# A change to a kernel

A Trainium2 kernel in raw Bass. Each change is traced through the code before it is run; then its result is given, and at the end why.

## The inputs

From the reference program:

~~~python
D_MODEL = 2048
BATCH = 1
SEQ = 256
DEPTH = 1
N_MEM = 256
BRANCH_W = 1024
N_BRANCH = 3
CHUNK = 128
SG_GROUPS = 8
SG_GROUP_W = BRANCH_W // SG_GROUPS
SSM_GROUP_W = 16
SSM_GROUPS = BRANCH_W // SSM_GROUP_W
SSM_STATE = 64
XA_HEADS = 4
XA_HEAD_DIM = BRANCH_W // XA_HEADS
N_IN = 7 * BRANCH_W + N_BRANCH * D_MODEL
EPS = 1e-6
DT_MIN = 1e-3
DT_MAX = 1e-1
EIG_CLIP = 1e-4
N_MIXERS = 2
GRID_W = 64
N_HEADS = 16
HEAD_DIM = D_MODEL // N_HEADS
WIN_H_MAX = 8
WIN_W = 16
CONV_WIDTH = 31
D_FF = 4 * D_MODEL
N_CONV_LAYERS = (DEPTH + N_MIXERS - 1) // N_MIXERS
N_NA_LAYERS = DEPTH // N_MIXERS
NORM_EPS = 1e-5
_drawn_inputs = setup_inputs
def setup_inputs(seed=0):
    out = dict(first_inputs(seed))
    for name, value in second_inputs(seed + 1).items():
        if name != "x":
            out[name + "_2"] = value
    return out
def setup_inputs(seed=0):
    import zlib
    import numpy as np
    out = dict(_drawn_inputs(seed))
    spreads = {}
    factors = {'mem_norm_g': 8.0,
     'sg_ln_g': 18.998,
     'sg_ln_b': 64.0,
     'ssm_a_re': 64.0,
     'ssm_a_im': 27.88,
     'ssm_log_dt': 28.112,
     'ssm_b_re': 38.296,
     'ssm_b_im': 38.296,
     'ssm_c_re': 37.992,
     'ssm_c_im': 38.536,
     'glu_w': 16.614,
     'glu_b': 64.0,
     'norm_mix_g_2': 6.061,
     'norm_ffn_g_2': 3.997,
     'final_norm_g_2': 7.809,
     'conv_b_pw1_2': 6.134,
     'conv_b_dw_2': 10.161,
     'conv_ln_g_2': 5.571,
     'conv_ln_b_2': 6.591,
     'conv_b_pw2_2': 4.078,
     'sg_b': 3.342}
    for name, (base, spread) in spreads.items():
        noise = np.random.default_rng([zlib.crc32(name.encode()), seed]).standard_normal(out[name].shape)
        drawn = base * np.exp(spread * noise) if base else spread * noise
        out[name] = __import__('jax').numpy.asarray(drawn.astype(out[name].dtype))
    for name, factor in factors.items():
        out[name] = (out[name] * factor).astype(out[name].dtype)
    return out
~~~

## The kernel

This version passes the check below. Parts that the changes do not touch are left out, as marked.

~~~python
import math
from contextlib import ExitStack
import numpy as np
import concourse.bass as bass
from concourse import mybir
F32 = mybir.dt.float32
F32R = mybir.dt.float32r
I32 = mybir.dt.int32
ALU = mybir.AluOpType
ACT = mybir.ActivationFunctionType
AX = mybir.AxisListType.X
T = 256
KB = 256
RAW, WN = 3, 4
CH = 1024
MAGIC = 12582912.0
C_OFF = {}
_n = 0
for _name, _w in (("pre", 16), ("memg", 16), ("post", 16), ("glub", 8), ("d", 8), ("mix", 16), ("ffn", 16),
                  ("fin", 16), ("bpw1", 32), ("bdw", 16), ("lng", 16), ("lnb", 16), ("bpw2", 16),
                  ("glng", 8), ("glnb", 8), ("wdw", 496), ("are", 32), ("aim", 32), ("ldt", 32), ("iota", 16)):
    C_OFF[_name] = (_n, _w)
    _n += _w
NCONST = _n
class Queue:
    def __init__(self, name, sem):
        self.name, self.sem, self.n, self.ops = name, sem, 0, []
    def do(self, fn, *waits):
        self.n += 1
        self.ops.append((waits, fn, (self.sem, 1)))
        return (self.sem, self.n)
    def dma(self, fn, sem, value, *waits):
        self.ops.append((waits, fn, (sem, 16)))
        return (sem, value)
    def plain(self, fn):
        self.ops.append(((), fn, None))
    def only_wait(self, *waits):
        self.ops.append((waits, None, None))
    def emit(self, eng):
        seen = {}
        def need(tok):
            sem, v = tok
            if seen.get(id(sem), 0) < v:
                eng.wait_ge(sem, v)
                seen[id(sem)] = v
        for waits, fn, inc in self.ops:
            for w in flat(waits):
                need(w)
            if fn is not None:
                ins = fn(eng, need)
                if inc is not None:
                    ins.then_inc(*inc)
def flat(x):
    if x is None:
        return
    if isinstance(x, list) or (isinstance(x, tuple) and (not x or isinstance(x[0], (tuple, list)) or x[0] is None)):
        for y in x:
            yield from flat(y)
    else:
        yield x
class Slots:
    def __init__(self, aps):
        self.aps, self.free, self.i = aps, [[] for _ in aps], -1
    def next(self):
        for _ in self.aps:
            self.i = (self.i + 1) % len(self.aps)
            if self.free[self.i] is not None:
                break
        free = self.free[self.i]
        assert free is not None
        self.free[self.i] = None
        return self.i, self.aps[self.i], free
class Pair:
    def __init__(self, both, n):
        self.hi, self.lo, self.tok = both[:, 0:n, :], both[:, n:2 * n, :], [None] * n
        self.both = both.rearrange("p (h n) t -> p h n t", h=2)
def hybrid(nc, a, out):
    with ExitStack() as ctx:
        _build(nc, a, out, ctx)
def _build(nc, a, out, ctx):
    def sem(name):
        return ctx.enter_context(nc.semaphore(name))
    ctx.enter_context(nc.sbuf_tensor("arena", [128, 212800 // 4], F32))
    base = 16512
    def at(name, off, n, dt=F32):
        return nc.alloc_sbuf_tensor_at(name, [128, n], dt, offset=base + off)[:, :]
# ... lines 87 to 99 left out
    def tiles(name, off, n, dt=F32):
        return at(name, off, n * T, dt).rearrange("p (n t) -> p n t", t=T)
# ... lines 102 to 104 left out
    Mf = tiles("Mf", o_M, 16)
# ... lines 106 to 116 left out
    Bs = at("Bs", o_F + 16 * K1, 2048).rearrange("p (r t n) -> p r t n", r=2, t=8)
    Cs = at("Cs", o_F + 24 * K1, 2048).rearrange("p (r k n) -> p r k n", r=2, k=32)
    tab = at("tab", o_F + 32 * K1, 2048).rearrange("p (s w k n) -> p s w k n", s=2, w=2, k=32)
    sq0 = tiles("sq0", o_YB, 16)
# ... lines 121 to 131 left out
    sgw = at("sgw", o_F, 1024).rearrange("p (g t) -> p g t", g=8)
    sgb = at("sgb", o_F + 4 * K1, 1024).rearrange("p (g t) -> p g t", g=8)
    qT = tiles("qT", o_X, 8)
    KT = tiles("KT", o_X + 8 * K1, 8)
    vn = at("vn", o_M, 2048).rearrange("p (c n) -> p c n", c=2)
    zb = tiles("zb", o_M + 8 * K1, 8)
# ... lines 138 to 144 left out
    bank = [ctx.enter_context(nc.psum_tensor(f"bank{i}", [128, 512], F32))[:, :] for i in range(8)]
    bfree = [[] for _ in range(8)]
# ... lines 147 to 150 left out
    sp = Queue("sp", sem("s_sp"))
    s_raw = [sem(f"s_raw{i}") for i in range(RAW)]
    def load(q, name, pairs, *waits):
        s = sem("s_" + name)
        for dst, src in pairs:
            tok = q.dma(lambda e, n, dst=dst, src=src: e.dma_start(dst, src), s, 16 * len(pairs), *waits)
        return tok
    def cv(name, i=0):
        off = C_OFF[name][0] + i
        return cst[:, off:off + 1]
    def cvs(name):
        off, w = C_OFF[name]
        return cst[:, off:off + w]
    def A(dst, src, func, *w, **kw):
        return act.do(lambda e, n: e.activation(dst, src, func, **kw), *w)
    def TT(dst, x, y, op, *w, q=None):
        return (q or dve).do(lambda e, n: e.tensor_tensor(dst, x, y, op), *w)
    def TS(dst, x, s1, s2, op0, op1, *w):
        if s2 is None:
            return dve.do(lambda e, n: e.tensor_scalar(dst, x, s1, None, op0), *w)
        return dve.do(lambda e, n: e.tensor_scalar(dst, x, s1, s2, op0, op1), *w)
    def STT(dst, x, s, y, op0, op1, *w):
        return dve.do(lambda e, n: e.scalar_tensor_tensor(dst, x, s, y, op0, op1), *w)
    def split(src, pair, t0, nt, waits, scale=None):
        hi, lo = pair.hi[:, t0:t0 + nt, :], pair.lo[:, t0:t0 + nt, :]
        kw = {} if scale is None else {"scale": scale}
        ta = A(hi, src, ACT.Copy, waits, **kw)
        if scale is None:
            td = TT(lo, src, hi.bitcast(F32), ALU.subtract, ta)
        else:
            td = STT(lo, src, scale, hi.bitcast(F32), ALU.mult, ALU.subtract, ta)
        for t in range(t0, t0 + nt):
            pair.tok[t] = [ta, td]
        return [ta, td]
    def comb(bk, done, dst, *w, scale=None):
        kw = {} if scale is None else {"scale": scale}
        ka = A(dst, bk[:, T:2 * T], ACT.Copy, done, *w, **kw)
        if scale is None:
            kd = TT(dst, dst, bk[:, 0:T], ALU.add, ka)
        else:
            kd = STT(dst, bk[:, 0:T], scale, dst, ALU.mult, ALU.add, ka)
        return kd, [ka, kd]
    chunks = []
    jobs = []
    def job(kind, w, idx, nch, acts, then):
        group((kind, w, idx, nch, acts, then))
    def group(*members, hooks={}):
        jobs.append(([(kind, nch, acts, then) for kind, w, idx, nch, acts, then in members], hooks))
        for c in range(members[0][3]):
            for kind, w, idx, nch, acts, then in members:
                chunks.append(w[idx, c, :, :])
# ... lines 202 to 205 left out
    state = {"split": 0, "dma": 0, "declared": False}
    def dma_chunk():
        c = state["dma"]
        if state["declared"] and c >= len(chunks):
            return
        s = c % RAW
        waits = [] if c < RAW else split_tok[c - RAW]
        dma_tok[c] = sp.dma(lambda e, n, c=c, s=s: e.dma_start(raw[:, s, :], chunks[c]),
                            s_raw[s], 16 * (c // RAW + 1), waits)
        state["dma"] += 1
    def split_chunk():
        c = state["split"]
        if c >= len(chunks):
            return
        r, s = c % RAW, c % WN
        free = pe_tok[c - WN] if c >= WN else None
        ta = A(wh[:, s, :], raw[:, r, :], ACT.Copy, dma_tok[c], free)
        on = pool if c in pool_chunks else dve
        td = TT(wl[:, s, :], raw[:, r, :], wh[:, s, :].bitcast(F32), ALU.subtract, dma_tok[c], ta, free, q=on)
        split_tok[c] = [ta, td]
        state["split"] += 1
        dma_chunk()
# ... lines 228 to 258 left out
    background = []
    def step():
        for g in list(background):
            try:
                next(g)
            except StopIteration:
                background.remove(g)
    def drain():
        while background:
            step()
    def run_jobs():
        c = 0
        b = 0
        for entry in jobs:
            if callable(entry):
                entry()
                continue
            members, hooks = entry
            bs = []
            for m in members:
                n = 2 if m[0] == "M" else 1
                bs.append([(b + x) % 4 for x in range(n)])
                b += n
            units = [(i, m) for i in range(members[0][1]) for m in range(len(members))]
            for u, (i, m) in enumerate(units):
                kind, nch, acts, then = members[m]
                while state["split"] < min(c + WN, len(chunks)):
                    split_chunk()
                s = c % WN
                first, last = i == 0, i == nch - 1
                waits = [split_tok[c]] + ([bfree[x] for x in bs[m]] if first else [])
                if kind != "M":
                    dst = bank[bs[m][0]]
                    pe_tok[c] = pe.do(lambda e, n, s=s, k0=8 * i, acts=acts, dst=dst, f=first, l=last, w=kind == "W":
                                      mm_tile(e, n, s, k0, acts, dst, f, l, w), *waits)
                else:
                    dsts = [bank[x] for x in bs[m]]
                    pe_tok[c] = pe.do(lambda e, n, s=s, k0=2 * i, acts=acts, dsts=dsts, f=first, l=last:
                                      mm_rows(e, n, s, k0, acts, dsts, f, l), *waits)
                c += 1
                if last:
                    if c < len(chunks) and state["split"] <= c + WN - 1:
                        split_chunk()
                    done = pe_tok[c - 1]
                    if kind == "T":
                        bfree[bs[m][0]] = then(bank[bs[m][0]][:, 0:T], done)
                    elif kind == "W":
                        bfree[bs[m][0]] = then(bank[bs[m][0]], done)
                    else:
                        for x, f in zip(bs[m], then([bank[x] for x in bs[m]], done)):
                            bfree[x] = f
                step()
                if u in hooks:
                    hooks[u]()
# ... lines 313 to 317 left out
    dma_chunk()
    t_x.append(x_load(sp, 2))
    dma_chunk()
    t_x.append(x_load(sp, 3))
    t_c = load(sp, "cst", [(cst[:, 16:NCONST], a["cst"][:, 16:NCONST])])
    t_ones = dve.do(lambda e, n: e.memset(ones, 1.0 / 2048))
    t_i0 = pool.do(lambda e, n: e.memset(ident, 0.0))
    t_id = pool.do(lambda e, n: e.affine_select(out=ident, in_=ident, compare_op=ALU.not_equal, fill=1.0, base=0,
                                                pattern=[[-1, 128]], channel_multiplier=1), t_i0)
    def tree(buf, n, w):
        tok = w
        while n > 1:
            n //= 2
            tok = TT(buf[:, 0:n, :], buf[:, 0:n, :], buf[:, n:2 * n, :], ALU.add, tok)
        return tok
    def mean_of(src, w, bk=7):
        return pe.do(lambda e, n: e.matmul(bank[bk][:, 0:T], ones, src, start=True, stop=True), w, t_ones, bfree[bk])
    def rstd_of(src, dst, eps, w, wd, bk=7, tm=None):
        tm = tm or mean_of(src, w, bk)
        te = TS(dst, bank[bk][:, 0:T], eps, None, ALU.add, None, tm, wd)
        bfree[bk] = [te]
        ts_ = A(dst, dst, ACT.Sqrt, te)
        return dve.do(lambda e, n: e.reciprocal(dst, dst), ts_)
    hp = Pair(Hr, 16)
    mp = Pair(Yr[:, 0:32, :], 16)
    hp0 = Pair(Yr[:, 0:32, :], 16)
    r_x, r_mem = Pb[1], Pb[0]
    def start_x():
        sq = []
        for i in range(4):
            for t in range(4 * i, 4 * i + 4):
                ka = A(hp0.hi[:, t, :], Xf[:, t, :], ACT.Copy, t_x[i], t_c0, scale=cv("pre", t))
                kd = STT(hp0.lo[:, t, :], Xf[:, t, :], cv("pre", t), hp0.hi[:, t, :].bitcast(F32), ALU.mult,
                         ALU.subtract, ka)
                hp0.tok[t] = [ka, kd]
            if i < 3:
                split_chunk()
        for i in range(4):
            sq.append(A(sq0[:, 4 * i:4 * i + 4, :], Xf[:, 4 * i:4 * i + 4, :], ACT.Square, t_x[i]))
        state["x_sum"] = tree(sq0, 16, sq)
    def scaled(buf, gname, rs, tr, pair, free=None):
        for t0 in range(0, 16, 2):
            tk = [STT(buf[:, t, :], buf[:, t, :], cv(gname, t), rs, ALU.mult, ALU.mult, tr, t_c)
                  for t in range(t0, t0 + 2)]
            split(buf[:, t0:t0 + 2, :], pair, t0, 2, [tk, free])
            yield
    def early():
        yield
        yield
        tr = rstd_of(sq0[:, 0, :], r_x, 1e-6, state["x_sum"], None)
        state["rx"] = tr
        t_mem = load(sp, "mem", [(Mf[:, :, :], a["memT"])])
        yield from scaled(Xf, "pre", r_x, tr, hp)
        t_BC = load(sp, "bc", [(Bs[:, :, :, :], a["BT"]), (Cs[:, :, :, :], a["CT"])])
        t_sg = load(sp, "sg", [(sgw[:, :, :], a["sgw"]), (sgb[:, :, :], a["sgb"])])
        state["bc"], state["sg"] = t_BC, t_sg
        state["x_done"] = [hp.tok[15], hp0.tok]
        sq = []
        for i in range(4):
            sq.append(A(sq0[:, 4 * i:4 * i + 4, :], Mf[:, 4 * i:4 * i + 4, :], ACT.Square, t_mem, tr))
            yield
        k = tree(sq0, 16, sq)
        yield
        tr = rstd_of(sq0[:, 0, :], r_mem, 1e-6, k, None)
        state["sq_done"] = tr
        background.append(s5_all())
        while "bx_done" not in state:
            yield
        yield from scaled(Mf, "memg", r_mem, tr, mp, state["bx_done"])
        state["mem_done"] = mp.tok[15]
    def s5_all():
        yield from s5_setup()
        yield from s5_main()
        yield from s5_gelu()
    TWO_PI = 2 * math.pi
    c1 = 6.28125
    c2 = float(np.float32(math.floor((TWO_PI - c1) * 2 ** 20) / 2 ** 20))
    c3 = float(np.float32(TWO_PI - c1 - c2))
    def reduce_angle(x, t, w):
        k = TS(t, x, 1 / TWO_PI, MAGIC, ALU.mult, ALU.add, w)
        k = TS(t, t, -MAGIC, None, ALU.add, None, k)
        yield
        for c in (c1, c2, c3):
            k = STT(x, t, -c, x, ALU.mult, ALU.add, k)
        yield
        return k
    def vexp(dst, x, t1, t2, w):
        k = TS(x, x, 88.7, -103.9, ALU.min, ALU.max, w)
        k = TS(t1, x, 1 / math.log(2), MAGIC, ALU.mult, ALU.add, k)
        k = TS(t1, t1, -MAGIC, None, ALU.add, None, k)
        yield
        k = STT(x, t1, -0.693359375, x, ALU.mult, ALU.add, k)
        k = STT(x, t1, 2.12194440e-4, x, ALU.mult, ALU.add, k)
        k2 = TS(t2, t1, 0.5, MAGIC, ALU.mult, ALU.add)
        k = TS(dst, x, 1 / 5040, None, ALU.mult, None, k)
        k2 = TS(t2, t2, -MAGIC, None, ALU.add, None, k2)
        yield
        for i, c in enumerate((1 / 720, 1 / 120, 1 / 24, 1 / 6, 0.5, 1.0)):
            k = STT(dst, dst, c, x, ALU.add, ALU.mult, k)
            if i == 0:
                k2 = TT(t1, t1, t2, ALU.subtract, k2)
            if i == 3:
                yield
        k = TS(dst, dst, 1.0, None, ALU.add, None, k)
        yield
        for t in (t1, t2):
# ... lines 424 to 427 left out
    V = lambda i: sv[:, i, :]
    s5 = {}
    def s5_setup():
        w = [state["sq_done"], state["x_done"]]
        k = TS(V(0), cvs("ldt"), 1.0, None, ALU.mult, None, w, t_c)
        k = yield from vexp(V(1), V(0), V(2), V(3), k)
        yield
        k = TS(V(4), cvs("are"), -1e-4, None, ALU.min, None, k)
        k = TT(V(5), V(4), V(1), ALU.mult, k)
        k = TT(V(6), cvs("aim"), V(1), ALU.mult, k)
        k = yield from vexp(V(7), V(5), V(2), V(3), k)
        yield
        k = yield from reduce_angle(V(6), V(2), k)
        k = TS(V(8), V(6), 16.0, None, ALU.mult, None, k)
        k = yield from reduce_angle(V(8), V(2), k)
        yield
        an = ang.rearrange("p (s k n) -> p s k n", s=2, k=32)
        io = cvs("iota")[:, None, :].broadcast_to((128, 32, 16))
        k1 = TT(an[:, 0, :, :], V(8)[:, :, None].broadcast_to((128, 32, 16)), io, ALU.mult, k)
        k = TT(an[:, 1, :, :], V(6)[:, :, None].broadcast_to((128, 32, 16)), io, ALU.mult, k)
        k = yield from reduce_angle(ang, angt, [k, k1])
        yield
        k = TS(ang, ang, 3.1415925, -3.1415925, ALU.min, ALU.max, k)
        ks = A(tab[:, :, 1, :, :], an, ACT.Sin, k)
        k = STT(angt, ang, -1.0, ang, ALU.mult, ALU.min, k)
        k = TS(angt, angt, math.pi / 2, None, ALU.add, None, k)
        kc = A(tab[:, :, 0, :, :], angt.rearrange("p (s k n) -> p s k n", s=2, k=32), ACT.Sin, k)
        yield
        lbr, lbi, lr, li = V(9), V(10), V(4), cvs("aim")
        k1 = TT(lbr, V(7), tab[:, 1, 0, :, 1], ALU.mult, ks, kc)
        k2 = TT(lbi, V(7), tab[:, 1, 1, :, 1], ALU.mult)
        k3 = TT(V(11), lr, lr, ALU.mult)
        k4 = TT(V(12), li, li, ALU.mult)
        k1 = TS(lbr, lbr, -1.0, None, ALU.add, None, k1)
        k3 = TT(V(11), V(11), V(12), ALU.add, k3, k4)
        k3 = dve.do(lambda e, n: e.reciprocal(V(11), V(11)), k3)
        yield
        a1 = TT(V(13), lbr, lr, ALU.mult, k1)
        a2 = TT(V(14), lbi, li, ALU.mult, k2)
        a3 = TT(V(15), lbi, lr, ALU.mult)
        a4 = TT(V(16), lbr, li, ALU.mult)
        a1 = TT(V(13), V(13), V(14), ALU.add, a1, a2)
        a3 = TT(V(15), V(15), V(16), ALU.subtract, a3, a4)
        a1 = TT(V(13), V(13), V(11), ALU.mult, a1, k3)
        a3 = TT(V(15), V(15), V(11), ALU.mult, a3)
        yield
        cr = V(13)[:, :, None].broadcast_to((128, 32, 32))
        ci = V(15)[:, :, None].broadcast_to((128, 32, 32))
        b1 = TT(ct[:, 0, :, :], Cs[:, 0, :, :], ci, ALU.mult, a3, state["bc"])
        yield
        b2 = TT(Cs[:, 0, :, :], Cs[:, 0, :, :], cr, ALU.mult, a1, b1)
        b3 = TT(ct[:, 1, :, :], Cs[:, 1, :, :], ci, ALU.mult)
        yield
        b4 = TT(Cs[:, 1, :, :], Cs[:, 1, :, :], cr, ALU.mult, b3)
        yield
        b5 = TT(Cs[:, 0, :, :], Cs[:, 0, :, :], ct[:, 1, :, :], ALU.subtract, b2, b3)
        yield
        b6 = STT(Cs[:, 1, :, :], Cs[:, 1, :, :], -1.0, ct[:, 0, :, :], ALU.mult, ALU.subtract, b4, b1)
        rk = TS(rr, V(7), 1.0, None, ALU.mult, None)
        s5["ready"] = [b5, b6, ks, kc, rk]
        s5["sv"] = [b5, b6, rk]
        state["s5_ready"] = True
        yield
    rr = cvs("ldt")
    av = {}
    u_tok = [None] * 8
    s5y = [None] * 8
    cs_free = [None, None]
    w_free = {"m": None, "n": None, "s": None, "p": None}
    def s5_tables(k):
        i = k % 2
        cs = wcs[i]
        def outer(dst, j, *w):
            d = dst.rearrange("p r (a b) -> p r a b", a=16)
            tok = []
            for r in range(2):
                x = tab[:, 0, r, k, :][:, :, None].broadcast_to((128, 16, 16))
                y = tab[:, 1, j, k, :][:, None, :].broadcast_to((128, 16, 16))
                tok.append(TT(d[:, r, :, :], x, y, ALU.mult, *w, q=pool))
            return tok
        p1 = outer(cs, 0, s5["ready"], cs_free[i])
# ... lines 509 to 521 left out
            def bu(e, n, tt=tt, q=q, bk=bk):
                for r in range(2):
                    ins = e.matmul(bank[bk][:, r * T:(r + 1) * T], Bs[32 * q:32 * q + 32, r, tt, :],
                                   uT[32 * q:32 * q + 32, tt, :], start=True, stop=True)
                return ins
# ... lines 527 to 554 left out
            def cy(k=k, q=q, tt=tt, n3=n3, n4=n4):
                def mm(e, n):
                    e.matmul(bank[6][32 * q:32 * q + 32, 0:T], Cs[:, 0, k, :], wn1[:, 0, :], start=True, stop=False)
                    return e.matmul(bank[6][32 * q:32 * q + 32, 0:T], Cs[:, 1, k, :], wn1[:, 1, :], start=False, stop=True)
                ty = pe.do(mm, n3, n4, bfree[6] if q == 0 else None)
                w_free["n"] = [ty]
                if q == 3:
                    s5y[tt] = STT(uT[:, tt, :], uT[:, tt, :], cv("d", tt), bank[6][:, 0:T], ALU.mult, ALU.add, ty)
                    bfree[6] = [s5y[tt]]
# ... lines 564 to 569 left out
    def s5_gelu():
        while "ya_done" not in state:
            yield
        for t in range(8):
            y = uT[:, t, :]
            si, s, fr = scr.next()
            k = A(s, y, ACT.Square, s5y[t], fr)
            yield
            k = TS(s, s, 0.044715, 1.0, ALU.mult, ALU.add, k)
            k = TT(s, s, y, ALU.mult, k)
            yield
            k = A(s, s, ACT.Tanh, k, scale=math.sqrt(2 / math.pi))
            yield
            k = STT(y, s, 1.0, y, ALU.add, ALU.mult, k)
            scr.free[si] = [k]
            yield
            s5y[t] = split(y, gp, t, 1, [k, state["ya_done"]], scale=0.5)
            yield
    def gated(bk, done, src_tok, other, pair, t, war=None):
        si, s, fr = scr.next()
        k0, rd = comb(bk, done, s, fr)
        k1 = A(s, s, ACT.Silu, k0)
        k3 = TT(s, s, other, ALU.mult, k1, src_tok)
        ks = split(s.rearrange("p (o t) -> p o t", o=1), pair, t, 1, [k3, war])
        scr.free[si] = ks
        return rd, ks
    def ev_bx(t):
        def f(bk, done):
            while "rx" not in state:
                step()
            k, rd = comb(bk, done, uT[:, t, :])
            u_tok[t] = TT(uT[:, t, :], uT[:, t, :], r_x, ALU.mult, k, state["rx"])
            return rd
        return f
    sums = small[:, 0:4].rearrange("p (c g) -> p c g", c=2)
    stat = small[:, 4:16]
    def ev_av(g):
        def f(bks, done):
            r = []
            for c in range(2):
                r.append([A(vn[:, c, g * 512:(g + 1) * 512], bks[c], ACT.Copy, done, state["mem_done"],
                            accum_out=sums[:, c, g:g + 1])])
            av[g] = r
            return r
        return f
    def spatial():
        def gen():
            yield
            tm = pool.do(lambda e, n: e.affine_select(out=sgw[:, :, :], in_=sgw[:, :, :], compare_op=ALU.is_ge, fill=0.0,
                                                      base=0, pattern=[[0, 8], [1, 128]], channel_multiplier=-1), state["sg"])
            st = [stat[:, 4 * c:4 * c + 4] for c in range(2)]
            k = []
            for c in range(2):
                k.append(TT(st[c][:, 0:1], sums[:, c, 0:1], sums[:, c, 1:2], ALU.add, av[0], av[1]))
            for c in range(2):
                k[c] = TS(st[c][:, 0:1], st[c][:, 0:1], -1.0 / 1024, None, ALU.mult, None, k[c])
            yield
            zf = zb.rearrange("p n t -> p (n t)")
            kv2 = [None, None]
            for c in range(2):
                k[c] = A(vn[:, c, :], vn[:, c, :], ACT.Identity, k[c], bias=st[c][:, 0:1])
                kv2[c] = A(zf[:, c * 1024:(c + 1) * 1024], vn[:, c, :], ACT.Square, k[c], accum_out=st[c][:, 1:2])
                yield
            for c in range(2):
                k[c] = TS(st[c][:, 1:2], st[c][:, 1:2], 1.0 / 1024, 1e-6, ALU.mult, ALU.add, kv2[c])
            yield
            for c in range(2):
                k[c] = A(st[c][:, 1:2], st[c][:, 1:2], ACT.Sqrt, k[c])
            yield
            for c in range(2):
                k[c] = dve.do(lambda e, n, c=c: e.reciprocal(st[c][:, 2:3], st[c][:, 1:2]), k[c])
            lb = TS(cvs("glnb"), cvs("glnb"), 2048.0, None, ALU.mult, None, t_c)
            yield
            vt = []
            for c in range(2):
                vt.append(A(vn[:, c, :], vn[:, c, :], ACT.Copy, k[c], scale=st[c][:, 2:3]))
                yield
            tb = [None] * 8
            for h in range(2):
                ks = pe.do(lambda e, n, h=h: e.matmul(bank[7], ones, sgw[:, 4 * h:4 * h + 4, :], start=True, stop=True),
                           tm, t_ones, bfree[7])
                yield
                for g in range(4 * h, 4 * h + 4):
                    tb[g] = STT(sgb[:, g, :], bank[7][:, (g % 4) * 128:(g % 4) * 128 + 128], cv("glnb", g), sgb[:, g, :],
                                ALU.mult, ALU.add, ks, lb, state["sg"])
                bfree[7] = [tb[4 * h + 3]]
                yield
            for g in range(8):
                bk = 7
                def z(e, n, g=g, bk=bk):
                    for c in range(2):
                        ins = e.matmul(bank[bk][:, c * 128:c * 128 + 128], vn[:, c, g * 128:g * 128 + 128],
                                       sgw[:, g, :], start=True, stop=True)
                    return ins
                tz = pe.do(z, vt, tm, bfree[bk])
                yield
                bb = sgb[:, g:g + 1, :].broadcast_to((128, 2, 128))
                k = STT(zb[:, g, :].rearrange("p (c t) -> p c t", c=2),
                        bank[bk][:, 0:T].rearrange("p (c t) -> p c t", c=2), cv("glng", g), bb, ALU.mult, ALU.add,
                        tz, kv2, tb[g])
                bfree[bk] = [k]
                av["z", g] = k
                yield
            state["sg_done"] = [k, tz]
        background.append(gen())
    def ev_au(t):
        def f(bk, done):
            si, s, fr = scr.next()
            k, rd = comb(bk, done, s, fr)
            k = TT(zb[:, t, :], zb[:, t, :], s, ALU.mult, k, av["z", t])
            scr.free[si] = [k]
            av["zu", t] = k
            return rd
        return f
    def ev_ag(t):
        def f(bk, done):
            r, ks = gated(bk, done, av["zu", t], zb[:, t, :], ya, t, state["kv_done"])
            state["zb_done"] = ks
            return r
        return f
    kv = {"K": [], "V": [], "q": []}
    def ev_k(t):
        def f(bk, done):
            k, rd = comb(bk, done, KT[:, t, :], state["x_done"], s5["sv"])
            kv["K"].append(k)
            return rd
        return f
    def ev_v(g):
        def f(bks, done):
            r = [[A(Vn[:, m, g * 512:(g + 1) * 512], bks[m], ACT.Copy, done, state["sg_done"])] for m in range(2)]
            kv["V"] += r
            return r
        return f
    def ev_q(t):
        def f(bk, done):
            k, rd = comb(bk, done, qT[:, t, :], state["x_done"], scale=1.0 / 16)
            kv["q"].append(k)
            return rd
        return f
    o_tok = [None] * 8
    def attention():
        def gen():
            pb_free = [None, None]
            pt_free = state["sg_done"]
            for h in range(4):
                pt = []
                for s in range(2):
                    bk = 7
                    def sc(e, n, h=h, s=s):
                        for d in range(2):
                            ins = e.matmul(bank[7][:, 0:T], qT[:, 2 * h + d, s * 128:s * 128 + 128], KT[:, 2 * h + d, :],
                                           start=d == 0, stop=d == 1)
                        return ins
                    ts_ = pe.do(sc, kv["K"], kv["q"], bfree[7])
                    P = Pb[s]
                    mx = stat[:, 4 * s:4 * s + 1]
                    sm = stat[:, 4 * s + 1:4 * s + 2]
                    yield
                    k = dve.do(lambda e, n, mx=mx: e.reduce_max(mx, bank[7][:, 0:T], AX), ts_, pb_free[s])
                    k = TS(mx, mx, -1.0, None, ALU.mult, None, k)
                    k = A(P, bank[7][:, 0:T], ACT.Exp, k, bias=mx, accum_out=sm)
                    bfree[7] = [k]
                    yield
                    k = dve.do(lambda e, n, sm=sm: e.reciprocal(sm, sm), k)
                    k = TS(P, P, sm, None, ALU.mult, None, k)
                    def tr(e, n, P=P):
                        for m in range(2):
                            ins = e.transpose(bank[7][:, 256 + m * 128:256 + m * 128 + 128], P[:, m * 128:m * 128 + 128], ident)
                        return ins
                    yield
                    k = pe.do(tr, k, t_id, bfree[7])
                    pb_free[s] = [k]
                    k = A(pT[:, :, s * 128:s * 128 + 128], bank[7][:, 256:512].rearrange("p (m t) -> p m t", m=2),
                          ACT.Copy, k, pt_free)
                    bfree[7] = [k]
                    pt.append(k)
                    yield
                last = []
                for d in range(2):
                    t = 2 * h + d
                    def pv(e, n, t=t):
                        for m in range(2):
                            ins = e.matmul(bank[7][:, 0:T], Vn[:, m, t * 128:t * 128 + 128], pT[:, m, :],
                                           start=m == 0, stop=m == 1)
                        return ins
                    k = pe.do(pv, pt, kv["V"], bfree[7])
                    last.append(k)
                    k = A(qT[:, t, :], bank[7][:, 0:T], ACT.Copy, k)
                    bfree[7] = [k]
                    o_tok[t] = k
                    yield
                pt_free = last
            state["att_done"] = [last, pb_free, k]
        background.insert(0, gen())
    def wait_attention():
        while o_tok[7] is None or "att_done" not in state:
            step()
    def ev_xg(t):
        def f(bk, done):
            r, ks = gated(bk, done, o_tok[t], qT[:, t, :], yx, t, state["att_done"])
            state["xg_done"] = ks
            return r
        return f
    gate = {}
    mg_tok = [None] * 16
    def ev_gate(t):
        def f(bk, done):
            si, s, fr = scr.next()
            k, rd = comb(bk, done, s, fr)
            gate[t] = (si, s, A(s, s, ACT.Tanh, k, scale=0.5))
            return rd
        return f
    def ev_branch(t, first):
        def f(bk, done):
            si, s, kg = gate[t]
            if first:
                k, rd = comb(bk, done, Mf[:, t, :], state["zb_done"])
                k = STT(Mf[:, t, :], s, 1.0, Mf[:, t, :], ALU.add, ALU.mult, k, kg)
                mg_tok[t] = k
                scr.free[si] = [k]
                return rd
            si2, s2, fr = scr.next()
            k, rd = comb(bk, done, s2, fr)
            k = STT(s2, s, 1.0, s2, ALU.add, ALU.mult, k, kg)
            k2 = TT(Mf[:, t, :], Mf[:, t, :], s2, ALU.add, k, mg_tok[t])
            scr.free[si] = [k]
            scr.free[si2] = [k2]
            mg_tok[t] = k2
            return rd
        return f
    mgp = Pair(Yr[:, 0:32, :], 16)
    def ev_branch_last(t):
        def f(bk, done):
            r = ev_branch(t, False)(bk, done)
            split(Mf[:, t:t + 1, :], mgp, t, 1, [mg_tok[t], state["yx_done"], state["glu_done"]], scale=0.5)
            return r
        return f
    def ev_glu(t):
        def f(bk, done):
            si, s, fr = scr.next()
            k0, rd = comb(bk, done, s, fr)
            k = TS(s, s, cv("glub", t), 0.5, ALU.add, ALU.mult, k0)
            k1 = A(s, s, ACT.Tanh, k)
            k2 = STT(uT[:, t, :], s, 1.0, uT[:, t, :], ALU.add, ALU.mult, k1, s5y[t])
            scr.free[si] = [k2]
            av["glu", t] = k2
            return rd
        return f
    def ev_bg(t):
        def f(bk, done):
            si, s, fr = scr.next()
            k0, rd = comb(bk, done, s, fr)
            k1 = A(s, s, ACT.Silu, k0)
            k3 = TT(s, s, uT[:, t, :], ALU.mult, k1, av["glu", t])
            ks = split(s.rearrange("p (o t) -> p o t", o=1), yb, t, 1, [k3, s5["work_done"]], scale=0.25)
            scr.free[si] = ks
            return rd
        return f
    W = a
    def call(fn):
        jobs.append(fn)
    def ensure(*keys):
        def f():
            while not all(k in state for k in keys):
                step()
        return f
    def mark_pe(name):
        def f():
            state[name] = [(pe.sem, pe.n)]
        return f
    group(*[("W", W["w_bx"], t, 2, hp0, ev_bx(t)) for t in range(4)])
    for t in range(4, 8):
        job("W", W["w_bx"], t, 2, hp0, ev_bx(t))
    pool_chunks.update(range(3, 32, 2))
    call(mark_pe("bx_done"))
    call(ensure("x_done"))
    for t in range(8):
        job("W", W["w_q"], t, 2, hp, ev_q(t))
    call(ensure("mem_done"))
    for g in range(2):
        job("M", W["w_av"], g, 8, hp, ev_av(g))
    call(spatial)
    call(ensure("s5_ready"))
    for t in range(8):
        job("W", W["w_k"], t, 2, mp, ev_k(t))
    call(ensure("sg_done"))
    for g in range(2):
        job("M", W["w_v"], g, 8, mp, ev_v(g))
    call(mark_pe("kv_done"))
    for t in range(8):
        job("W", W["w_au"], t, 2, hp, ev_au(t))
        job("W", W["w_ag"], t, 2, hp, ev_ag(t))
    call(attention)
    for t in range(16):
        job("W", W["w_g0"], t, 2, hp, ev_gate(t))
        job("W", W["w_b0"], t, 1, ya, ev_branch(t, True))
    call(mark_pe("ya_done"))
    call(ensure("att_done"))
    for t in range(8):
        job("W", W["w_xg"], t, 2, hp, ev_xg(t))
    for t in range(16):
        job("W", W["w_g2"], t, 2, hp, ev_gate(t))
        job("W", W["w_b2"], t, 1, yx, ev_branch(t, False))
    call(drain)
    call(mark_pe("yx_done"))
    for t in range(8):
        job("W", W["w_glu"], t, 1, gp, ev_glu(t))
    def after_glu():
        state["glu_done"] = [(pe.sem, pe.n)]
    call(after_glu)
    for t in range(8):
        job("W", W["w_bg"], t, 2, hp, ev_bg(t))
# ... lines 882 to 885 left out
    def square_sum(src, w, key, q=None):
        si, s, fr = scr2.next()
        k = A(s, src, ACT.Square, w, fr)
        dst = keep[key[1]]
        if acc.get(key) is None:
            k2 = TS(dst, s, 1.0, None, ALU.mult, None, k, acc.get(("free", key[1])))
        else:
            k2 = TT(dst, dst, s, ALU.add, k, acc[key])
        acc[key] = k2
        scr2.free[si] = [k2]
        return k
    f_tok = [None] * 16
    def ev_out(t):
        def f(bk, done):
            if t == 0:
                act.plain(lambda e, n: e.preload_act_table(ACT.Sqrt))
            si, s, fr = scr2.next()
            k, rd = comb(bk, done, s, fr, state["F_free"])
            k2 = square_sum(s, k, ("post", 0))
            f_tok[t] = A(F0[:, t, :], s, ACT.Copy, k, state["F_free"], scale=cv("post", t))
            scr2.free[si] = [f_tok[t], k2]
            return rd
        return f
    t_x2 = []
    def reload_x():
        state["F_free"] = [yb.tok, state["att_done"], s5["work_done"]]
        t_x2.append(load(sp, "xagain", [(Xf[:, :, :], a["xT"])], state["xg_done"]))
# ... lines 913 to 919 left out
        tr = rstd_of(keep[0], keep[1], 1e-6, acc["post", 0], None)
        sq, war = [], [(pe.sem, pe.n), mg_tok, mgp.tok]
# ... lines 922 to 931 left out
        def msum(e, n):
            for t in range(16):
                n(sq[t])
                ins = e.matmul(bank[7][:, 0:T], ones, F0[:, t, :], start=t == 0, stop=t == 15)
            return ins
        tm = pe.do(msum, bfree[7])
        tr = rstd_of(None, keep[3], 1e-5, None, None, tm=tm)
# ... lines 939 to 948 left out
    def ev_a(t):
        def f(bk, done):
            si, s, fr = scr2.next()
            conv_in[t] = (si, s, A(s, bk, ACT.Identity, done, fr, bias=cv("bpw1", t)))
            return [conv_in[t][2]]
        return f
    def ev_gt(t):
        def f(bk, done):
            if t == 0:
                state["hb"] = TS(hb, cvs("bpw1")[:, 16:32], 0.5, None, ALU.mult, None)
            si, s, fr = scr2.next()
            kt = A(s, bk, ACT.Tanh, done, fr, state["hb"], scale=0.5, bias=hb[:, t:t + 1])
            sa, sap, ka = conv_in[t]
            while t >= 4 and c_tok[t - 4] is None:
                step()
            pi, pad, pf = pads.next()
            if t < 4:
                z1 = dve.do(lambda e, n: e.memset(pad, 0.0), state["h1"], x_tok[15])
            else:
                z1 = None
            ku = STT(pad[:, 15:271], s, 1.0, sap, ALU.add, ALU.mult, kt, ka, pf, z1)
            scr2.free[si] = [ku]
            scr2.free[sa] = [ku]
            conv_in["u", t] = (pi, pad, ku)
            if t % 2:
                background.append(conv(t - 1))
            return [kt]
# ... lines 976 to 998 left out
    def halve_w():
        state["F1_free"] = [(pe.sem, pe.n), (dve.sem, dve.n), (act.sem, act.n)]
        state["wdw"] = TS(cvs("wdw"), cvs("wdw"), 0.5, None, ALU.mult, None, t_c)
# ... lines 1002 to 1008 left out
    def until(i):
        while c_tok[i] is None:
            step()
# ... lines 1012 to 1015 left out
        def msum(bk, src, t0, t1, waits, scale_last):
            def f(e, n):
                for t in range(t0, t1):
                    for x in flat(waits[t]):
                        n(x)
                    ins = e.matmul(bank[bk][:, 0:T], ones, src[:, t, :], start=t == 0, stop=t == scale_last)
                return ins
            return pe.do(f, t_ones, bfree[bk] if t0 == 0 else None)
        km = msum(7, Mf, 0, 14, c_tok, 13)
        km = A(mA, bank[7][:, 0:T], ACT.Copy, km, scale=2048.0 / (14 * 128))
        bfree[7] = [km]
        kc, ks = [None] * 16, [None] * 16
        def centre(t0, nt):
            m = Mf[:, t0:t0 + nt, :]
            k = TT(m, m, one(mA).broadcast_to((128, nt, T)), ALU.subtract, km, c_tok[t0:t0 + nt])
            k2 = A(F1[:, t0:t0 + nt, :], m, ACT.Square, k, state["F1_free"])
            for t in range(t0, t0 + nt):
                kc[t], ks[t] = k, k2
# ... lines 1034 to 1043 left out
        bfree[7] = [k1]
        k = TT(m2, m1, m1, ALU.mult, k1)
        k = STT(m2, bank[6][:, 0:T], 1e-5, m2, ALU.add, ALU.subtract, k2, k)
        bfree[6] = [k]
# ... lines 1048 to 1061 left out
        def f(bk, done):
            k = STT(Xf[:, t, :], bk[:, 0:T], cv("bpw2", t), Xf[:, t, :], ALU.add, ALU.add, done, x_tok[t])
            k = TT(Xf[:, t, :], Xf[:, t, :], bk[:, T:2 * T], ALU.add, k)
            x_tok[t] = k
            ka = A(h2.hi[:, t, :], Xf[:, t, :], ACT.Copy, k, scale=cv("ffn", t))
            kd = STT(h2.lo[:, t, :], Xf[:, t, :], cv("ffn", t), h2.hi[:, t, :].bitcast(F32), ALU.mult, ALU.subtract, ka)
            h2.tok[t] = [ka, kd]
            square_sum(Xf[:, t, :], k, ("ffn", 0))
            if t == 0:
                act.plain(lambda e, n: e.preload_act_table(ACT.Sqrt))
            return [k]
# ... lines 1073 to 1075 left out
    def pre_ffn():
        state["r_ffn"] = rstd_of(keep[0], keep[1], 1e-5, acc["ffn", 0], None)
    call(pre_ffn)
    hid = [Pair(Yr[:, 0:32, :], 16) for _ in range(4)]
    def ev_up(q, t):
        def f(bk, done):
            si, s, fr = scr2.next()
            k, rd = comb(bk, done, s, fr)
            k = TT(s, s, keep[1], ALU.mult, k, state["r_ffn"])
            k2 = STT(s, s, 0.0, s, ALU.max, ALU.mult, k)
            ks = split(s.rearrange("p (o t) -> p o t", o=1), hid[q], t, 1, [k2, state["war_hid"]])
            scr2.free[si] = ks
            return rd
        return f
    def ev_dn(q, t):
        def f(bk, done):
            k = TT(Xf[:, t, :], Xf[:, t, :], bk[:, 0:T], ALU.add, done, x_tok[t])
            k = TT(Xf[:, t, :], Xf[:, t, :], bk[:, T:2 * T], ALU.add, k)
            x_tok[t] = k
            if q == 3:
                square_sum(Xf[:, t, :], k, ("fin", 2))
            return [k]
        return f
    def mark():
        state["war_hid"] = [(pe.sem, pe.n)]
    for q in range(4):
        call(mark)
        for t in range(16):
            job("W", W["w_up"], 16 * q + t, 2, h2, ev_up(q, t))
        for t in range(16):
            job("W", W["w_dn"], 16 * q + t, 2, hid[q], ev_dn(q, t))
    s_out = sem("s_out")
    def finish():
        tr = rstd_of(keep[2], keep[3], 1e-5, acc["fin", 2], None)
        for i in range(4):
            for t in range(4 * i, 4 * i + 4):
                k = STT(Xf[:, t, :], Xf[:, t, :], cv("fin", t), keep[3], ALU.mult, ALU.mult, tr, x_tok[t])
            tok = sp.dma(lambda e, n, i=i: e.dma_start(out[:, 4 * i:4 * i + 4, :], Xf[:, 4 * i:4 * i + 4, :]),
                         s_out, 16 * (i + 1), k)
        sp.only_wait(tok)
    call(finish)
    state["declared"] = True
    start_x()
    background.append(early())
    run_jobs()
    drain()
    with nc.Block() as block:
        @block.sync
        def _(e):
            sp.emit(e)
        @block.gpsimd
        def _(e):
            pool.emit(e)
        @block.scalar
        def _(e):
            act.emit(e)
        @block.vector
        def _(e):
            dve.emit(e)
        @block.tensor
        def _(e):
            pe.emit(e)
def kernel(**x):
    import concourse.bacc as bacc
    from concourse.bass_utils import run_bass_kernel_spmd
    f = np.float32
    def cols(v):
        return np.asarray(v).reshape(-1, 128).T
    def tilesT(w):
        k, n = w.shape
        return np.ascontiguousarray(w.reshape(k // 1024, 8, 128, n // 128, 128).transpose(3, 0, 2, 1, 4)
                                    .reshape(n // 128, k // 1024, 128, 1024))
    def tilesM(w):
        k, n = w.shape
        return np.ascontiguousarray(w.reshape(k // 256, 2, 128, n // 512, 512).transpose(3, 0, 2, 1, 4)
                                    .reshape(n // 512, k // 256, 128, 1024))
    def actT(v):
        return np.ascontiguousarray(v[0].reshape(256, 16, 128).transpose(2, 1, 0))
    x = {k: np.asarray(v) for k, v in x.items()}
    pg = lambda v: v.reshape(32, 2, 64).transpose(1, 2, 0).reshape(128, 32)
    ldt = np.ascontiguousarray(np.broadcast_to(x["ssm_log_dt"][0][:, None], (64, 64)))
    wdw = x["conv_w_dw_2"][0].reshape(31, 16, 128).transpose(2, 1, 0).reshape(128, 496)
    parts = {
# ... lines 1159 to 1161 left out
        "bdw": cols(x["conv_b_dw_2"][0]), "lng": cols(x["conv_ln_g_2"][0]), "lnb": cols(x["conv_ln_b_2"][0]),
        "bpw2": cols(x["conv_b_pw2_2"][0]), "wdw": wdw, "glng": cols(x["sg_ln_g"][0]), "glnb": cols(x["sg_ln_b"][0]), "are": pg(x["ssm_a_re"][0]), "aim": pg(x["ssm_a_im"][0]),
        "ldt": pg(ldt), "iota": np.ascontiguousarray(np.broadcast_to(np.arange(16, dtype=f), (128, 16))),
    }
    cst = np.ascontiguousarray(np.concatenate([parts[k] for k in C_OFF], axis=1))
    BT = np.zeros((128, 2, 8, 128), f)
    CT = np.zeros((128, 2, 32, 32), f)
# ... lines 1169 to 1193 left out
    aps = {k: nc.dram_tensor(f"in_{k}", v.shape, mybir.dt.from_np(v.dtype), kind="ExternalInput").ap()
           for k, v in arrays.items()}
    out = nc.dram_tensor("out_y", (128, 16, 256), F32, kind="ExternalOutput").ap()
# ... lines 1197 to 1201 left out
~~~

## The check

Each version is built for the chip and then run in the instruction-level simulator with its race detector on. The run must end, and the outputs must be finite and agree with the reference within bounds. A version can fail by a data race, a semaphore race, a deadlock, NaN or inf, wrong values, a read of memory that it has not written, or a refusal by the build. The simulator fills memory that was never written with NaN and refuses most reads of bytes that still belong to an earlier tile.

## Change 1, to the kernel above

~~~diff
--- before.py
+++ after.py
@@ -361,20 +361,37 @@
                   for t in range(t0, t0 + 2)]
             split(buf[:, t0:t0 + 2, :], pair, t0, 2, [tk, free])
             yield
+    t_mem = [None] * 4
+    def more_loads():
+        for i in range(4):
+            yield
+            t_mem[i] = load(sp, f"mem{i}", [(Mf[:, 4 * i:4 * i + 4, :], a["memT"][:, 4 * i:4 * i + 4, :])])
+            yield
+        bc = []
+        for r in range(2):
+            bc.append(load(sp, f"b{r}", [(Bs[:, r, :, :], a["BT"][:, r, :, :])]))
+            yield
+            yield
+            bc.append(load(sp, f"c{r}", [(Cs[:, r, :, :], a["CT"][:, r, :, :])]))
+            yield
+            yield
+        state["bc"] = bc
+        g1 = load(sp, "sgw", [(sgw[:, :, :], a["sgw"])])
+        yield
+        yield
+        state["sg"] = [g1, load(sp, "sgb", [(sgb[:, :, :], a["sgb"])])]
     def early():
         yield
         yield
         tr = rstd_of(sq0[:, 0, :], r_x, 1e-6, state["x_sum"], None)
         state["rx"] = tr
-        t_mem = load(sp, "mem", [(Mf[:, :, :], a["memT"])])
         yield from scaled(Xf, "pre", r_x, tr, hp)
-        t_BC = load(sp, "bc", [(Bs[:, :, :, :], a["BT"]), (Cs[:, :, :, :], a["CT"])])
-        t_sg = load(sp, "sg", [(sgw[:, :, :], a["sgw"]), (sgb[:, :, :], a["sgb"])])
-        state["bc"], state["sg"] = t_BC, t_sg
         state["x_done"] = [hp.tok[15], hp0.tok]
         sq = []
         for i in range(4):
-            sq.append(A(sq0[:, 4 * i:4 * i + 4, :], Mf[:, 4 * i:4 * i + 4, :], ACT.Square, t_mem, tr))
+            while t_mem[i] is None:
+                yield
+            sq.append(A(sq0[:, 4 * i:4 * i + 4, :], Mf[:, 4 * i:4 * i + 4, :], ACT.Square, t_mem[i], tr))
             yield
         k = tree(sq0, 16, sq)
         yield
@@ -473,6 +490,8 @@
         yield
         cr = V(13)[:, :, None].broadcast_to((128, 32, 32))
         ci = V(15)[:, :, None].broadcast_to((128, 32, 32))
+        while "bc" not in state:
+            yield
         b1 = TT(ct[:, 0, :, :], Cs[:, 0, :, :], ci, ALU.mult, a3, state["bc"])
         yield
         b2 = TT(Cs[:, 0, :, :], Cs[:, 0, :, :], cr, ALU.mult, a1, b1)
@@ -613,37 +632,13 @@
             return r
         return f
     def spatial():
-        def gen():
-            yield
+        def bias():
+            while "sg" not in state:
+                yield
             tm = pool.do(lambda e, n: e.affine_select(out=sgw[:, :, :], in_=sgw[:, :, :], compare_op=ALU.is_ge, fill=0.0,
                                                       base=0, pattern=[[0, 8], [1, 128]], channel_multiplier=-1), state["sg"])
-            st = [stat[:, 4 * c:4 * c + 4] for c in range(2)]
-            k = []
-            for c in range(2):
-                k.append(TT(st[c][:, 0:1], sums[:, c, 0:1], sums[:, c, 1:2], ALU.add, av[0], av[1]))
-            for c in range(2):
-                k[c] = TS(st[c][:, 0:1], st[c][:, 0:1], -1.0 / 1024, None, ALU.mult, None, k[c])
-            yield
-            zf = zb.rearrange("p n t -> p (n t)")
-            kv2 = [None, None]
-            for c in range(2):
-                k[c] = A(vn[:, c, :], vn[:, c, :], ACT.Identity, k[c], bias=st[c][:, 0:1])
-                kv2[c] = A(zf[:, c * 1024:(c + 1) * 1024], vn[:, c, :], ACT.Square, k[c], accum_out=st[c][:, 1:2])
-                yield
-            for c in range(2):
-                k[c] = TS(st[c][:, 1:2], st[c][:, 1:2], 1.0 / 1024, 1e-6, ALU.mult, ALU.add, kv2[c])
-            yield
-            for c in range(2):
-                k[c] = A(st[c][:, 1:2], st[c][:, 1:2], ACT.Sqrt, k[c])
-            yield
-            for c in range(2):
-                k[c] = dve.do(lambda e, n, c=c: e.reciprocal(st[c][:, 2:3], st[c][:, 1:2]), k[c])
             lb = TS(cvs("glnb"), cvs("glnb"), 2048.0, None, ALU.mult, None, t_c)
             yield
-            vt = []
-            for c in range(2):
-                vt.append(A(vn[:, c, :], vn[:, c, :], ACT.Copy, k[c], scale=st[c][:, 2:3]))
-                yield
             tb = [None] * 8
             for h in range(2):
                 ks = pe.do(lambda e, n, h=h: e.matmul(bank[7], ones, sgw[:, 4 * h:4 * h + 4, :], start=True, stop=True),
@@ -654,23 +649,57 @@
                                 ALU.mult, ALU.add, ks, lb, state["sg"])
                 bfree[7] = [tb[4 * h + 3]]
                 yield
-            for g in range(8):
-                bk = 7
-                def z(e, n, g=g, bk=bk):
-                    for c in range(2):
-                        ins = e.matmul(bank[bk][:, c * 128:c * 128 + 128], vn[:, c, g * 128:g * 128 + 128],
-                                       sgw[:, g, :], start=True, stop=True)
+            state["sg_bias"] = [tm, tb]
+        def gen():
+            while 1 not in av or "sg_bias" not in state:
+                yield
+            tm, tb = state["sg_bias"]
+            st = [stat[:, 4 * c:4 * c + 4] for c in range(2)]
+            k = []
+            for c in range(2):
+                k.append(TT(st[c][:, 0:1], sums[:, c, 0:1], sums[:, c, 1:2], ALU.add, av[0], av[1]))
+            for c in range(2):
+                k[c] = TS(st[c][:, 0:1], st[c][:, 0:1], -1.0 / 1024, None, ALU.mult, None, k[c])
+            yield
+            zf = zb.rearrange("p n t -> p (n t)")
+            kv2 = [None, None]
+            for c in range(2):
+                k[c] = A(vn[:, c, :], vn[:, c, :], ACT.Identity, k[c], bias=st[c][:, 0:1])
+                kv2[c] = A(zf[:, c * 1024:(c + 1) * 1024], vn[:, c, :], ACT.Square, k[c], accum_out=st[c][:, 1:2])
+                yield
+            for c in range(2):
+                k[c] = TS(st[c][:, 1:2], st[c][:, 1:2], 1.0 / 1024, 1e-6, ALU.mult, ALU.add, kv2[c])
+            yield
+            for c in range(2):
+                k[c] = A(st[c][:, 1:2], st[c][:, 1:2], ACT.Sqrt, k[c])
+            yield
+            for c in range(2):
+                k[c] = dve.do(lambda e, n, c=c: e.reciprocal(st[c][:, 2:3], st[c][:, 1:2]), k[c])
+            yield
+            vt = []
+            for c in range(2):
+                vt.append(A(vn[:, c, :], vn[:, c, :], ACT.Copy, k[c], scale=st[c][:, 2:3]))
+                yield
+            for g0 in range(0, 8, 2):
+                def z(e, n, g0=g0):
+                    for g in (g0, g0 + 1):
+                        for c in range(2):
+                            o = 256 * (g - g0) + 128 * c
+                            ins = e.matmul(bank[7][:, o:o + 128], vn[:, c, g * 128:g * 128 + 128], sgw[:, g, :],
+                                           start=True, stop=True)
                     return ins
-                tz = pe.do(z, vt, tm, bfree[bk])
+                tz = pe.do(z, vt, tm, bfree[7])
                 yield
-                bb = sgb[:, g:g + 1, :].broadcast_to((128, 2, 128))
-                k = STT(zb[:, g, :].rearrange("p (c t) -> p c t", c=2),
-                        bank[bk][:, 0:T].rearrange("p (c t) -> p c t", c=2), cv("glng", g), bb, ALU.mult, ALU.add,
-                        tz, kv2, tb[g])
-                bfree[bk] = [k]
-                av["z", g] = k
+                for g in (g0, g0 + 1):
+                    o = 256 * (g - g0)
+                    k = STT(zb[:, g, :].rearrange("p (c t) -> p c t", c=2),
+                            bank[7][:, o:o + 256].rearrange("p (c t) -> p c t", c=2), cv("glng", g),
+                            sgb[:, g:g + 1, :].broadcast_to((128, 2, 128)), ALU.mult, ALU.add, tz, kv2, tb[g])
+                    av["z", g] = k
+                bfree[7] = [k]
                 yield
             state["sg_done"] = [k, tz]
+        background.append(bias())
         background.append(gen())
     def ev_au(t):
         def f(bk, done):
@@ -845,10 +874,10 @@
     call(ensure("x_done"))
     for t in range(8):
         job("W", W["w_q"], t, 2, hp, ev_q(t))
+    call(spatial)
     call(ensure("mem_done"))
     for g in range(2):
         job("M", W["w_av"], g, 8, hp, ev_av(g))
-    call(spatial)
     call(ensure("s5_ready"))
     for t in range(8):
         job("W", W["w_k"], t, 2, mp, ev_k(t))
@@ -1117,6 +1146,7 @@
     state["declared"] = True
     start_x()
     background.append(early())
+    background.append(more_loads())
     run_jobs()
     drain()
     with nc.Block() as block:
~~~

### Trace

1. The diff in order.
- A new generator `more_loads` makes ten single-DMA loads, each on its own semaphore: four slices of `Mf`, two of `Bs`, two of `Cs`, then `sgw` and `sgb`. It sets `state["bc"]` and `state["sg"]` as lists.
- `early` loses its loads and polls `t_mem[i]`.
- `s5_setup` polls `"bc"` before `b1`.
- `spatial` splits into `bias` (sgw, sgb, glnb, bank 7) and `gen` (statistics, vn, zb, bank 7). Its z stage now handles two groups per bank fill, columns 0:512.
- `call(spatial)` moves ahead of `ensure("mem_done")`.
- `more_loads` is appended to `background` after `early`.

2. Shapes of the loads. `BT` is (128,2,8,128) and `CT` is (128,2,32,32). `Bs[:, r, :, :]` is 128x8x128 and `Cs[:, r, :, :]` is 128x32x32, so both match. `actT` gives (128,16,256), and slice i covers tiles 4i..4i+3 on each side. The union for i=0..3 is 16 tiles; r=0,1 covers both halves. Nothing is left unfilled.

3. Waits. Each `load` has one pair and returns `(s, 16)` on a fresh semaphore. The Trainium skill (DMA page) says only the full 16 means the data landed, and warns about DMAs sharing one semaphore; here none is shared. Does `flat` open the new lists? `state["bc"]` is a list of `(sem, 16)`. The list branch recurses, and each tuple has a semaphore first, so it is yielded whole. `state["sg"] = [g1, load(...)]` works the same way.

4. Step counts for `more_loads`. Trip i=0 yields in step 1 and loads in step 2; i=1 loads in step 4, i=2 in 6, i=3 in 8. Then b0 comes in step 9, c0 in 11, b1 in 13, c1 in 15. In step 17 `state["bc"]` is set and sgw is loaded; in step 19 sgb is loaded and `"sg"` appears.

5. Step counts for `early`. Steps 1 and 2 yield. Step 3 records `rstd_of` and the first `scaled` trip, and steps 3 to 10 hold its eight trips. Step 11 sets `x_done` and records the first Square; `t_mem[0]` dates from step 2. Squares 1 to 3 fall in steps 12 to 14, after loads in 4, 6 and 8. Each waits `t_mem[i]`, so no None token slips in. The tree is in step 15 and the memory `rstd_of` in step 16.

6. Are destinations free when the loads issue earlier? The first slice of `Mf` moves from step 3 to 2, and b0 from 11 to 9; the other `Mf` slices, the rest of Bs/Cs and sgw/sgb move later or stay. The printed lines show no access to `Mf` before its load: `start_x` touches Xf, hp0 and sq0. `Bs` is not accessed there either. The offsets of some arrays are left out, so overlaps with those are not judged. sgw lies at o_F, sgb at +4K1, Bs at +16K1, Cs at +24K1: separate.

7. Does anything read Cs or Bs early? `s5_setup` starts only after step 16, and `b1` comes many yields later. The new poll plus the wait on all four tokens closes Cs. `b5` and `b6` follow b1, and `s5["ready"]` carries that order. The waits of the `bu` matmul are left out; if they rest on `state["bc"]`, the list still works.

8. Where does `spatial` now run? The bx jobs give 8 grouped units plus 8, so 16 steps; w_q adds 16. `spatial` is called at about step 32. Can `bias` collide on bank 7? It records `ks`, yields, then records `tb` and sets `bfree[7]`. A bank 7 matmul recorded during that yield would use a stale `bfree[7]`. The memory `rstd_of` is such a user, but it was recorded in step 16, sixteen steps before. It also has no yield inside, and `bias` waits its `te`. The printed `cy` uses bank 6; the `bk` of `bu` is left out. The before version already held bank 7 across the same kind of yield while s5 work was in the background, and printed main jobs use banks 0..3 (`% 4`).

9. `bias` against `gen` on bank 7: `while 1 not in av or "sg_bias" not in state` holds `gen` until `bias` ends. Attention is called after `ensure("sg_done")`, so it does not overlap either.

10. `bias` data. `tm` waits both sg tokens, `ks` waits `tm` and `t_ones`, and `tb[g]` waits `ks`, `lb`, sg. glnb is doubled nowhere else: `lb` is recorded once. For h=0 groups 0..3 read bank columns 0..511, then `bfree[7] = [tb[3]]`; h=1 waits it. The ScalarE/VectorE queues are strict FIFO in the skill's PSUM page, so the last DVE token covers the earlier reads.

11. `gen` starts before the av data? Key 1 enters `av` only in `ev_av(1)`; ev_av(0) is recorded earlier, and its job precedes. `av[0]` and `av[1]` are therefore tokens. The moved `call(spatial)` does not expose vn over Mf: the vn writes wait `state["mem_done"]`, after the retained ensure. zb, over the upper half of Mf, is first written by Square following `k[c]`, which depends on `av[0], av[1]`.

12. The z loop. g0=0: g=0 writes columns 0 and 128, g=1 writes 256 and 384. The middle trip g0=4 and last trip g0=6 use the same columns with groups 4,5 and 6,7. The outputs fit 512 fp32, one bank. Does each `start=True` damage its neighbours? The skill's PSUM page says `first_mm` clears bits, not data; nothing accumulates later, so the values stay. The reader slices 0:256 and 256:512, split as c,t, and matches the writer. The next trip waits `bfree[7] = [k]`, the second STT, with the first ahead of it on the same queue. `tz` covers all four matmuls.

13. The zb write in the STT waits `kv2` and `tz`; `kv2` covers the Square scratch in zb. `tb[g]` covers sgb. All eight `av["z", g]` are set before `sg_done`, which precedes w_v and the au jobs. The final `sg_done = [k, tz]` covers the last vn, sgw and sgb reads for ev_v.

14. Can build-time polling hang? `bias` needs `"sg"` (step 19), `gen` needs both av jobs and `bias`, and `ensure("sg_done")` keeps stepping. Each recorded wait refers to an op already recorded, so engine queues follow one topological order. No dependency points forward.

15. Fewer steps inside `ensure("sg_done")` shift s5_main later relative to the jobs. `s5_gelu` still waits `ya_done`, and `drain` precedes the glu jobs, so its tokens exist. A later gelu holds no more scratch slots at a time than before. Seven extra semaphores are few; whether a name such as `s_c0` exists in the omitted lines cannot be told.

16. Weighing. No fault follows from the printed lines. The riskiest access is the bank 7 use in `bias`, held across a yield while `early` may still be alive. The count in steps 5 and 8 closes it, with `"sg_bias" not in state` keeping `gen` off. The forecast is a pass; the remaining doubt lies in omitted offsets and names.

Verdict before the run: it passes the check (chance of passing: 88 in 100).

### Result

The version passed the check.

## Why change 1 passed

A near version failed with a data race:

~~~text
PsumBankConflict: PSUM bank conflict (core 0): DVE READ(bank7) and the earlier PE WRITE(bank7) both use PSUM bank 7, partitions 0-31, and nothing orders them: the earlier instruction is PE instruction #868 and engine DVE is only synchronized with PE instructions through #848.
Prior Instruction I-13467 :  PE Matmult out=[dt.float32@bank7_set+384:[[512, 128], [1, 128]]] in=[dt.float32@sgw_82_set+128:[[1024, 128], [1, 128]], dt.float32@vn_86_set+1152:[[2048, 128], [1, 128]]] start_tensor_calc=True stop_tensor_calc=True tile_size=(128, 128) tile_position=(0, 0)  update:S[s_pe]++1
[cut]
~~~

From that version to this one:

~~~diff
--- before.py
+++ after.py
@@ -681,24 +681,22 @@
                 vt.append(A(vn[:, c, :], vn[:, c, :], ACT.Copy, k[c], scale=st[c][:, 2:3]))
                 yield
-            halves = [bfree[7], bfree[7]]
-            tz = [None] * 8
-            for g in range(9):
-                if g < 8:
-                    o = 256 * (g % 2)
-                    def z(e, n, g=g, o=o):
+            for g0 in range(0, 8, 2):
+                def z(e, n, g0=g0):
+                    for g in (g0, g0 + 1):
                         for c in range(2):
-                            ins = e.matmul(bank[7][:, o + c * 128:o + c * 128 + 128], vn[:, c, g * 128:g * 128 + 128],
-                                           sgw[:, g, :], start=True, stop=True)
-                        return ins
-                    tz[g] = pe.do(z, vt, tm, halves[g % 2])
-                if g:
-                    g0, o = g - 1, 256 * ((g - 1) % 2)
-                    k = STT(zb[:, g0, :].rearrange("p (c t) -> p c t", c=2),
-                            bank[7][:, o:o + 256].rearrange("p (c t) -> p c t", c=2), cv("glng", g0),
-                            sgb[:, g0:g0 + 1, :].broadcast_to((128, 2, 128)), ALU.mult, ALU.add, tz[g0], kv2, tb[g0])
-                    halves[g0 % 2] = [k]
-                    av["z", g0] = k
+                            o = 256 * (g - g0) + 128 * c
+                            ins = e.matmul(bank[7][:, o:o + 128], vn[:, c, g * 128:g * 128 + 128], sgw[:, g, :],
+                                           start=True, stop=True)
+                    return ins
+                tz = pe.do(z, vt, tm, bfree[7])
                 yield
-            bfree[7] = halves
+                for g in (g0, g0 + 1):
+                    o = 256 * (g - g0)
+                    k = STT(zb[:, g, :].rearrange("p (c t) -> p c t", c=2),
+                            bank[7][:, o:o + 256].rearrange("p (c t) -> p c t", c=2), cv("glng", g),
+                            sgb[:, g:g + 1, :].broadcast_to((128, 2, 128)), ALU.mult, ALU.add, tz, kv2, tb[g])
+                    av["z", g] = k
+                bfree[7] = [k]
+                yield
             state["sg_done"] = [k, tz]
         background.append(bias())
~~~

The easiest place to break is PSUM bank 7 in the z stage. The columns of groups `g0` and `g0 + 1` are disjoint, but the skill's PSUM page and the message both count a conflict by bank and 32-partition quadrant, not by column.

Here `tz = pe.do(z, vt, tm, bfree[7])` is one PE operation holding all four matmuls. Both STT reads wait for `tz`, and `bfree[7] = [k]` makes the next fill wait for the second read. VectorE's strict FIFO puts the first read ahead of it. PE writing and DVE reading therefore alternate.

The near version recorded `tz[g]` before the read of group `g - 1`, guarded on bank 7 only by `halves[g % 2]`, and of the z stage's PE operations that read waited only for `tz[g0]`. The message's PE write at `bank7_set+384`, with `sgw_82_set+128` and `vn_86_set+1152`, is group 1, second `c`. The unordered DVE read is likely group 0's STT; its instruction is cut from the message. DVE was synchronized only through #848, not #868.

The loads hold separately: every slice has its own semaphore, and `early`, `s5_setup` and `bias` poll until the tokens exist.

The trace in hindsight. The forecast was right. Step 12 decided it: `tz` covers four matmuls and `bfree[7] = [k]` orders the next fill.

Step 10, "glnb is doubled nowhere else": `lb` multiplies by 2048.0.

Step 16, "while `early` may still be alive": its memory `scaled` trips take steps 17 to 24 and it ends in 25, before `spatial` at 32. Step 16 also ranks `bias` riskiest; the near run failed on group 1 of the z loop.

Steps 6, 7, 8 and 15 leave offsets, the `bu` waits and bank, and semaphore names to omitted lines. The pass settles these doubts for the build and simulator only; chip behaviour was not run.

To carry over. When a PSUM bank is split into column halves for double buffering, check that each engine's read and the other engine's next write to that bank and quadrant are ordered, because disjoint columns do not separate them.
